# A change to a kernel

A Trainium2 kernel in raw Bass. Each change is traced through the code before it is run; then its result is given, and at the end why.

## The inputs

From the reference program:

~~~python
D_MODEL = 1024
BATCH = 1
SEQ = 1024
DEPTH = 2
CHUNK = 64
Q_BLOCK = 128
F32 = jnp.float32
HEAD_DIM = 64
N_HEADS_SB = 8
N_HEADS_FOX = 8
FORGET_BIAS = 3.0
N_HEADS_DSA = 16
DSA_LATENT = 192
DSA_ROPE = 64
DSA_KEY_DIM = DSA_ROPE + DSA_LATENT
DSA_V_HEAD = 64
IDX_HEADS = 16
IDX_DIM = 64
IDX_TOPK = 256
IDX_SCALE = (IDX_HEADS * IDX_DIM) ** -0.5
ROPE_THETA = 500000.0
D_FF = 2816
CONV_WIDTH = 3
LN_EPS = 1e-5
ALPHA = (2 * DEPTH) ** 0.25
BETA = (8 * DEPTH) ** -0.25
W_IN_AB = 3 * (N_HEADS_SB + N_HEADS_FOX) * HEAD_DIM + N_HEADS_FOX
W_IN_C = N_HEADS_DSA * DSA_KEY_DIM + DSA_ROPE + DSA_LATENT + IDX_HEADS * IDX_DIM + IDX_DIM + IDX_HEADS
kernel_name = 'hybrid_stickbreak_fox_dsa_convffn'
_drawn_inputs = setup_inputs
def setup_inputs(seed: int = 0) -> dict:
    key = jax.random.key(seed)
    ks = jax.random.split(key, 32)
    nrm = lambda k, shape, scale: jax.random.normal(k, shape, F32) * scale
    offsets = jax.random.randint(ks[1], (BATCH, 1), 0, 4096, dtype=jnp.int32)
    positions = (offsets + jnp.arange(SEQ, dtype=jnp.int32)[None, :]).astype(jnp.int32)
    inp = {'x': nrm(ks[0], (BATCH, SEQ, D_MODEL), 1.0), 'positions': positions}
    d_in = D_MODEL ** -0.5
    inp['l0_w_in'] = nrm(ks[2], (D_MODEL, W_IN_AB), d_in)
    inp['l0_b_f'] = FORGET_BIAS + nrm(ks[3], (N_HEADS_FOX,), 0.1)
    inp['l0_w_o'] = nrm(ks[4], (D_MODEL, D_MODEL), d_in * BETA)
    inp['l0_ln1_g'] = 1.0 + nrm(ks[5], (D_MODEL,), 0.02)
    inp['l0_ln1_b'] = nrm(ks[6], (D_MODEL,), 0.02)
    inp['l0_w_up'] = nrm(ks[7], (D_MODEL, 2 * D_FF), d_in)
    inp['l0_conv_w'] = nrm(ks[8], (CONV_WIDTH, D_FF), CONV_WIDTH ** -0.5)
    inp['l0_conv_b'] = nrm(ks[9], (D_FF,), 0.02)
    inp['l0_w_down'] = nrm(ks[10], (D_FF, D_MODEL), D_FF ** -0.5 * BETA)
    inp['l0_ln2_g'] = 1.0 + nrm(ks[11], (D_MODEL,), 0.02)
    inp['l0_ln2_b'] = nrm(ks[12], (D_MODEL,), 0.02)
    inp['l1_w_in'] = nrm(ks[13], (D_MODEL, W_IN_C), d_in)
    inp['l1_w_uv'] = nrm(ks[14], (N_HEADS_DSA, DSA_LATENT, DSA_V_HEAD), DSA_LATENT ** -0.5)
    inp['l1_w_o'] = nrm(ks[15], (N_HEADS_DSA * DSA_V_HEAD, D_MODEL), (N_HEADS_DSA * DSA_V_HEAD) ** -0.5 * BETA)
    inp['l1_ln1_g'] = 1.0 + nrm(ks[16], (D_MODEL,), 0.02)
    inp['l1_ln1_b'] = nrm(ks[17], (D_MODEL,), 0.02)
    inp['l1_w_up'] = nrm(ks[18], (D_MODEL, 2 * D_FF), d_in)
    inp['l1_conv_w'] = nrm(ks[19], (CONV_WIDTH, D_FF), CONV_WIDTH ** -0.5)
    inp['l1_conv_b'] = nrm(ks[20], (D_FF,), 0.02)
    inp['l1_w_down'] = nrm(ks[21], (D_FF, D_MODEL), D_FF ** -0.5 * BETA)
    inp['l1_ln2_g'] = 1.0 + nrm(ks[22], (D_MODEL,), 0.02)
    inp['l1_ln2_b'] = nrm(ks[23], (D_MODEL,), 0.02)
    return inp
def setup_inputs(seed=0):
    import zlib
    import numpy as np
    out = dict(_drawn_inputs(seed))
    spreads = {}
    factors = {'l0_b_f': 64.0,
     'l0_conv_b': 8.0,
     'l0_ln2_g': 2.688,
     'l1_ln1_g': 2.785,
     'l1_ln1_b': 2.782,
     'l1_conv_b': 8.0,
     'l1_ln2_g': 7.971,
     'l1_ln2_b': 8.211}
    for name, (base, spread) in spreads.items():
        noise = np.random.default_rng([zlib.crc32(name.encode()), seed]).standard_normal(out[name].shape)
        drawn = base * np.exp(spread * noise) if base else spread * noise
        out[name] = __import__('jax').numpy.asarray(drawn.astype(out[name].dtype))
    for name, factor in factors.items():
        out[name] = (out[name] * factor).astype(out[name].dtype)
    return out
~~~

## The kernel

This version passes the check below. Parts that the changes do not touch are left out, as marked.

~~~python
import numpy as np
from contextlib import ExitStack
import concourse.bass as bass
from concourse import mybir
F32 = mybir.dt.float32
BF16 = mybir.dt.bfloat16
I32 = mybir.dt.int32
ALU = mybir.AluOpType
ACT = mybir.ActivationFunctionType
AX = mybir.AxisListType
P = 128
D_MODEL = 1024
SEQ = 1024
DEPTH = 2
KT = D_MODEL // P
TB = SEQ // P
HALF = SEQ // 2
CHUNK = 64
HEAD_DIM = 64
N_SB = 8
N_FOX = 8
N_PAIRS = (N_SB + N_FOX) // 2
# ... lines 23 to 29 left out
IDX_SCALE = float(IDX_HEADS * IDX_DIM) ** -0.5
SB_SCALE = float(HEAD_DIM) ** -0.5
# ... lines 32 to 37 left out
MASKED = -1e30
HIDDEN_SCORE = -1e38
TAKEN_SCORE = -3e38
SLOTS = 4
# ... lines 42 to 54 left out
def trailing(pair, slot, kind, prev, lag, after_turn=None):
# ... lines 56 to 62 left out
def wait_if(eng, semaphore, value):
    if not isinstance(value, int) or value > 0:
        eng.wait_ge(semaphore, value)
# ... lines 66 to 73 left out
        self.base, self.used_base = dict(uses), dict(used)
        self.order, self.per_iter = [], {s: 0 for s in range(SLOTS)}
        for slot, _ in pieces:
# ... lines 77 to 90 left out
def program(nc, t_in, out):
    with ExitStack() as ctx:
# ... lines 93 to 99 left out
        class Room:
            def __init__(self, at):
                self.at = at
            def __call__(self, name, shape, dt):
                t = sb(name, shape, dt, self.at)
                self.at += (int(np.prod(shape[1:])) * (2 if dt == BF16 else 4) + 31) // 32 * 32
                return t
# ... lines 107 to 115 left out
        ident = keep("ident", [P, P], F32)
        ident_b = keep("ident_b", [P, P], BF16)
        mask_strict = keep("mask_strict", [P, P], BF16)
        mask_causal = keep("mask_causal", [P, P], BF16)
# ... lines 120 to 126 left out
        tiny = keep("tiny", [P, 8], F32)
        ones = keep("ones", [P, 1], F32)
# ... lines 129 to 133 left out
        xt_hi = wroom("xt_hi", [P, KT, SEQ], BF16)
        xt_lo = wroom("xt_lo", [P, KT, SEQ], BF16)
# ... lines 136 to 138 left out
        ps = ctx.enter_context(nc.psum_tensor("ps", [P, 8, 512], F32))
        def banks(b):
            return ps[:, b:b + 2, :].rearrange("p a n -> p (a n)")
# ... lines 142 to 148 left out
        feed_qkv = Feed(uses, used, lambda n, i: t_in["l0_qkv"][3 * i + n], [(0, 1024), (1, 1024), (2, 1024)],
                        N_PAIRS, counted=False)
# ... lines 151 to 159 left out
        feed_o0 = strips("l0_o", 4, 2)
# ... lines 161 to 175 left out
        def load_first(sp, feed):
            for n in range(len(feed.pieces)):
                if feed.order[n] == 0:
                    load_piece(sp, feed, n, 0)
        def load_rest(sp, feed):
            for n in range(len(feed.pieces)):
                if feed.order[n] > 0:
                    load_piece(sp, feed, n, 0)
            if feed.iters > 1:
                with sp.Fori(1, feed.iters) as i:
                    for n in range(len(feed.pieces)):
                        load_piece(sp, feed, n, i)
        def split_piece(pool, feed, n, i):
            slot, cols = feed.pieces[n]
            pool.wait_ge(w_loaded[slot], 16 * (feed.use(n, i) + 1))
            pool.wait_ge(w_used[slot], feed.used(n, i))
            pool.tensor_tensor(w_hi[slot][:, 0:cols], w_stage[slot][:, 0:cols], ones[:, 0:1].to_broadcast([P, cols]),
                               ALU.mult).then_inc(w_cast[slot], 1)
            pool.wait_ge(w_cast[slot], feed.use(n, i) + 1)
            pool.tensor_tensor(w_lo[slot][:, 0:cols], w_stage[slot][:, 0:cols], w_hi[slot][:, 0:cols],
                               ALU.subtract).then_inc(w_split[slot], 1)
        def split_first(pool, feed, ns=range(SLOTS)):
            for n in range(len(feed.pieces)):
                if feed.order[n] == 0 and feed.slot(n) in ns:
                    split_piece(pool, feed, n, 0)
        def split_rest(pool, feed):
            for n in range(len(feed.pieces)):
                if feed.order[n] > 0:
                    split_piece(pool, feed, n, 0)
            if feed.iters > 1:
                with pool.Fori(1, feed.iters) as i:
                    for n in range(len(feed.pieces)):
                        split_piece(pool, feed, n, i)
        def products(pe, feed, n, i, bank, act_hi, act_lo, k0, k1, first, last):
            slot = feed.slot(n)
            pe.wait_ge(w_split[slot], feed.use(n, i) + 1)
            for k in range(k0, k1):
                wh = w_hi[slot][:, (k - k0) * P:(k - k0 + 1) * P]
                wl = w_lo[slot][:, (k - k0) * P:(k - k0 + 1) * P]
                for m, (w, a) in enumerate(((wh, act_hi), (wh, act_lo), (wl, act_hi))):
                    for h in range(2):
                        mm = pe.matmul(ps[:, bank + h, :], w, a[:, k, h * HALF:(h + 1) * HALF],
                                       start=(first and k == k0 and m == 0),
                                       stop=(last and k == k1 - 1 and m == 2))
            mm.then_inc(w_used[slot], 1)
        def product_part(pe, feed, n, h, ks):
            slot, bank = feed.slot(n), 2 * n
            for k in ks:
                wh, wl = w_hi[slot][:, k * P:(k + 1) * P], w_lo[slot][:, k * P:(k + 1) * P]
                for m, (w, a) in enumerate(((wh, xt_hi), (wh, xt_lo), (wl, xt_hi))):
# ... lines 226 to 239 stand in the diff
        wf_lo = room("wf_lo", [P, KT, 8], BF16)
        gate_b = room("gate_b", [8, 1], F32)
# ... lines 242 to 252 stand in the diff
        s_xh, s_xl = sem("xt_hi_written"), sem("xt_lo_written")
        s_const = sem("const_step")
# ... lines 255 to 260 stand in the diff
        pi_b = float(np.floor(rest * 2 ** 17) / 2 ** 17)
# ... lines 262 to 392 stand in the diff
        score_z = [low(f"score_z{b}", [P, SEQ], F32) for b in range(2)]
        soft_a = [low(f"soft_a{b}", [P, SEQ], F32) for b in range(2)]
        prob = [low(f"prob{b}", [P, SEQ], F32) for b in range(2)]
        assert low.at <= arena
        room = Room(arena)
        mix_hi = room("mix_hi", [P, KT, SEQ], BF16)
        mix_lo = room("mix_lo", [P, KT, SEQ], BF16)
        prob += [room(f"prob{b}", [P, SEQ], F32) for b in range(2, 4)]
        z_at += [room.at, room.at + 4 * KB]
        score_z += [room(f"score_z{b}", [P, SEQ], F32) for b in range(2, 4)]
# ... lines 403 to 408 stand in the diff
        s_sfree = sem("score_bank_read")
        s_r, s_ab, s_e, s_ln, s_sc, s_sub = [sem(n) for n in
            ("relu_ready", "abs_ready", "exp_ready", "log1p_ready", "suffix_ready", "exponent_ready")]
        s_mx, s_nm, s_ri = sem("max_ready"), sem("neg_max_ready"), sem("inverse_ready")
        s_ph = sem("prob_hi_written")
        s_wsb, s_wfox = sem("sb_weights_ready"), sem("fox_weights_ready")
        s_pv, s_oh, s_ol = sem("pv_ready"), sem("mix_hi_written"), sem("mix_lo_written")
# ... lines 416 to 439 stand in the diff
                    mm.then_inc(s_pj, 1)
        def proj_slot(pe, slot, pair):
            for e, slots in enumerate(half_slots):
                if slot in slots:
                    at, of = slots.index(slot), len(slots)
                    proj_half(pe, e, pair, range((8 * at + of - 1) // of, (8 * at + 8 + of - 1) // of))
        def proj_ends(slot, pair, project, first):
# ... lines 447 to 462 stand in the diff
            if e == 4:
# ... lines 464 to 470 stand in the diff
            wait_if(dve, s_qk, STEPS * (pair - 1) + 8 * (hh + 1))
            dve.wait_ge(s_pjl, 6 * pair + 4)
            rows = slice(hh * HEAD_DIM, (hh + 1) * HEAD_DIM)
            for dst, src in ((q_hi, nq_hi), (q_lo, nq_lo), (k_hi, nk_hi), (k_lo, nk_lo)):
                dve.tensor_copy(dst[rows, :], src[rows, :]).then_inc(s_cur, 1)
        def make_current_v(dve, hh, pair):
            wait_if(dve, s_pv, 4 * (pair - 1) + 2 * (hh + 1))
            dve.wait_ge(s_pjl, 6 * pair + 6)
            cols = slice(hh * HEAD_DIM, (hh + 1) * HEAD_DIM)
            for dst, src in ((v_hi, nv_hi), (v_lo, nv_lo)):
                dve.tensor_copy(dst[:, :, cols], src[:, :, cols]).then_inc(s_curv, 1)
        def batch_list(t):
            i, at = query_block(t), batches_through(t) - (2 if query_block(t) >= 4 else 1)
            if i < 4:
                return [(at, 0, i + 1)]
            return [(at, 0, 4), (at + 1, 4, i - 3)]
        def group_end(t):
            return t % 8 // 4 if t % 4 == 3 else None
        class Turning:
            def __init__(self, tag, prob, parts, pt_hi, pt_lo, group_done):
# ... lines 491 to 493 left out
                self.hi = sem(f"{tag}_turned_hi")
                self.lo = sem(f"{tag}_turned_lo")
                assert BATCHES % 2 == 0
            def turn(self, pe, pair, t, weights, ready, in_parts):
                pe.wait_ge(weights, ready)
                for n, j0, m in batch_list(t):
                    wait_if(pe, self.lo, BATCHES * pair + n - 1)
# ... lines 501 to 527 left out
        parts0 = [[sb(f"prob_{n}{b}", [P, SEQ], BF16, z_at[b] + 2 * KB * a) for a, n in enumerate(("hi", "lo"))]
                  for b in range(4)]
# ... lines 530 to 537 left out
        def pair_tensor(pe, pair, kind, prev, project):
            for slot in slots_of(kind, prev, 5):
                if kind:
# ... lines 541 to 548 left out
                    for c in range(0, n, 512):
# ... lines 550 to 555 left out
                        for m, (a, b) in enumerate(parts):
                            mm = pe.matmul(bank[:, 0:w], a, b, start=(m == 0), stop=(m == 2 and kind == "sb" and not ends))
                        if kind == "fox":
                            mm = pe.matmul(bank[:, 0:w], pick_now[:, hh, :], cum_rows[:, c:c + w],
                                           start=False, stop=not ends)
                        if ends:
                            mask = mask_strict if kind == "sb" else mask_causal
                            mm = pe.matmul(bank[:, w - P:w], ident_b[:, :], mask[:, :], start=False, stop=True)
                    mm.then_inc(s_qk, 1)
                    if project:
                        proj_slot(pe, slot, pair + 1)
                for part, cuts in enumerate((((0, 3), (0, 1)), ((3, TB), (1, TB // 2)))):
# ... lines 568 to 571 left out
                    hh, g = group // 2, group % 2
                    if g == 0 and part == 0:
                        pe.wait_ge(s_curv, 4 * p + 2 * (hh + 1))
                    if part == 0:
                        pe.wait_ge(turning.lo, BATCHES * p + batches_through(4 * group + 3))
                        wait_if(pe, s_ol, 4 * p + group)
                    for j in range(*cuts[g]):
                        qs = max(0, j - 4) * P if g == 0 else j * P
                        ends = j == (TB, TB // 2)[g] - 1
                        for m, (v, pt) in enumerate(((v_hi, pt_hi), (v_lo, pt_hi), (v_hi, pt_lo))):
                            mm = pe.matmul(ps[hh * 64:hh * 64 + 64, 7, qs:512], v[:, j, hh * 64:hh * 64 + 64],
                                           pt[g][:, j, qs:512], start=(j == 0 and m == 0),
                                           stop=(ends and m == 2), skip_group_check=True)
# ... lines 585 to 590 stand in the diff
                    turning.turn(pe, p, t, s_wfox, STEPS * (p - N_SB // 2) + t + 1, True)
        def mix_views(group, pair):
            hh, g = group // 2, group % 2
            rows, cols = slice(hh * 64, hh * 64 + 64), slice((1 - g) * 512, (1 - g) * 512 + 512)
            return mix_hi[rows, pair, cols], mix_lo[rows, pair, cols], ps[rows, 7, :]
        def pair_scalar(act, pair, kind, prev, project):
            own = pair - N_SB // 2
            for slot in slots_of(kind, prev, 5):
                t, n = slot, (query_block(slot) + 1) * P
                for e, p in proj_ends(slot, pair, project, prev is None) if kind else ():
# ... lines 601 to 606 stand in the diff
                    p, group = found
                    hi, _, src = mix_views(group, p)
                    act.wait_ge(s_pv, 4 * p + group + 1)
                    act.activation(hi, src, ACT.Copy).then_inc(s_oh, 1)
                if kind == "sb":
                    act.wait_ge(s_qk, STEPS * pair + t + 1)
                    wait_if(act, s_sub, STEPS * pair + t - 3)
                    act.activation(score_z[t % 4][:, 0:n], banks(2 * (t % 2))[:, 0:n], ACT.Copy,
                                   scale=SB_SCALE).then_inc(s_sfree, 1)
                two_back, p2, t2 = trailing(pair, slot, kind, prev, 2)
                n2 = (query_block(t2) + 1) * P
                if two_back == "fox":
                    act.wait_ge(s_ri, STEPS * (p2 - N_SB // 2) + t2 + 1)
                    wait_if(act, turning.made, turning.prob_free(p2, t2))
                    act.activation(parts0[t2 % 4][0][:, 0:n2], prob[t2 % 4][:, 0:n2], ACT.Copy,
                                   scale=row_inv[:, t2 % 4:t2 % 4 + 1]).then_inc(s_ph, 1)
                if kind == "fox":
                    act.wait_ge(s_nm, STEPS * (pair - N_SB // 2) + t + 1)
# ... lines 625 to 629 left out
                    act.activation(prob[t % 4][:, 0:n], banks(2 * (t % 2))[:, 0:n], ACT.Exp, scale=SB_SCALE,
                                   bias=neg_max[:, t % 4:t % 4 + 1],
# ... lines 632 to 634 left out
                if one_back == "sb":
                    act.wait_ge(s_ab, STEPS * p1 + t1 + 1)
                    act.activation(soft, soft, ACT.Exp, scale=-1.0).then_inc(s_e, 1)
                if two_back == "sb":
                    w = prob[t2 % 4][:, 0:n2]
                    act.wait_ge(s_sub, STEPS * p2 + t2 + 1)
                    act.activation(w, w, ACT.Exp).then_inc(s_wsb, 1)
# ... lines 642 to 701 left out
        def split_qkv_hi(pool, n, pair):
            pool.wait_ge(w_loaded[n], 16 * (feed_qkv.use(n, pair) + 1))
            pool.wait_ge(s_pj, 6 * (pair - 1) + 2 * (n + 1))
            pool.tensor_tensor(w_hi[n][:, :], w_stage[n][:, :], ones[:, 0:1].to_broadcast([P, KT * P]),
                               ALU.mult).then_inc(w_cast[n], 1)
        def split_qkv_lo(pool, n, pair):
            pool.wait_ge(w_cast[n], feed_qkv.use(n, pair) + 1)
            pool.tensor_tensor(w_lo[n][:, :], w_stage[n][:, :], w_hi[n][:, :], ALU.subtract).then_inc(w_split[n], 1)
        def pair_gpsimd_sb(pool, pair):
            for t in range(STEPS):
                n = (query_block(t) + 1) * P
                pool.wait_ge(s_sc, STEPS * pair + t + 1)
                pool.tensor_tensor(prob[t % 4][:, 0:n], score_z[t % 4][:, 0:n], prob[t % 4][:, 0:n],
                                   ALU.subtract).then_inc(s_sub, 1)
                if t == 2:
                    split_qkv_hi(pool, 2, pair + 1)
                elif t == 3:
                    split_qkv_lo(pool, 2, pair + 1)
                elif t in (6, 11):
                    split_qkv_hi(pool, t // 11, pair + 2)
                elif t in (7, 12):
                    split_qkv_lo(pool, t // 12, pair + 2)
        def pick_head(pool, pair, hh):
            if not isinstance(pair, int) or pair > N_SB // 2:
                pool.wait_ge(s_qk, STEPS * (pair - 1) + 8 * (hh + 1))
            pool.tensor_copy(pick_now[:, hh:hh + 1, :],
                             cum_pick[:, bass.ds(2 * (pair - N_SB // 2) + hh, 1), :]).then_inc(s_pick, 1)
        def all_pairs(eng, each):
            first_fox = N_SB // 2
            each(eng, 0, "sb", None, True)
            with eng.Fori(1, first_fox) as pair:
                each(eng, pair, "sb", "sb", True)
            each(eng, first_fox, "fox", "sb", True)
            with eng.Fori(first_fox + 1, N_PAIRS - 1) as pair:
# ... lines 736 to 815 stand in the diff
            body = len(feed.pieces) // pps
            room = Room(free_at)
            yt = [room(f"yt{b}_{tag}", [P, SEQ], F32) for b in range(2)]
# ... lines 819 to 829 left out
            def sync_program(sp):
                if load_x is not None:
                    sp.dma_start(x_res[:, :, :], load_x).then_inc(s_x, 16)
                load_rest(sp, feed)
# ... lines 834 to 844 left out
            def gpsimd_program(pool):
# ... lines 846 to 849 left out
                for b in range(TB):
                    pool.wait_ge(s_g, b + 1)
                    pool.tensor_tensor(x_res[:, b, :], x_res[:, b, :], b_rows[:, :], ALU.add).then_inc(s_b, 1)
# ... lines 853 to 1053 left out
        room = Room(arena)
# ... lines 1055 to 1093 left out
            def _(sp):
                for t, tab in ((0, rope_i), (2, rope_q)):
                    for c in range(2):
                        rows = P if t == 0 else ROPE
                        sp.dma_start(tab[c][0:rows, :], tables[t + c][0:rows, :]).then_inc(s_tl5, 16)
                load_rest(sp, feed_small)
                load_first(sp, feed_qidx)
                load_rest(sp, feed_qidx)
                load_first(sp, feed_q)
            @block.gpsimd
            def _(pool):
                split_rest(pool, feed_small)
                split_first(pool, feed_qidx)
                split_rest(pool, feed_qidx)
                split_first(pool, feed_q)
# ... lines 1109 to 1255 left out
        room = Room(after_score)
# ... lines 1257 to 1297 left out
            def _(pe):
                for r in range(4):
                    products(pe, feed_q, r, 0, 2 * r, xt_hi, xt_lo, 0, KT, True, True)
                with pe.Fori(1, feed_q.iters) as i:
                    for r in range(4):
                        pe.wait_ge(s_cp, 4 * i + r - 3)
                        products(pe, feed_q, r, i, 2 * r, xt_hi, xt_lo, 0, KT, True, True)
# ... lines 1305 to 1372 left out
        room = Room(arena + 8 * KB + 2 * TB * LATENT * 2 + (sum(span) * 2 + 31) // 32 * 32)
# ... lines 1374 to 1601 left out
            def _(pe):
                all_latent_pairs(pe, latent_tensor)
            @block.scalar
            def _(act):
                all_latent_pairs(act, latent_scalar)
            @block.vector
            def _(dve):
                all_latent_pairs(dve, latent_vector)
# ... lines 1610 to 1616 left out
def tiles(w, cols=P):
# ... lines 1618 to 1679 left out
    arrays, t_in = {}, {}
    for name, v in d.items():
        arrays[f"in_{name}"] = v
        t_in[name] = nc.dram_tensor(f"in_{name}", v.shape, mybir.dt.from_np(v.dtype), kind="ExternalInput").ap()
# ... lines 1684 to 1687 left out
~~~

## The check

Each version is built for the chip and then run in the instruction-level simulator with its race detector on. The run must end, and the outputs must be finite and agree with the reference within bounds. A version can fail by a data race, a semaphore race, a deadlock, NaN or inf, wrong values, a read of memory that it has not written, or a refusal by the build. The simulator fills memory that was never written with NaN and refuses most reads of bytes that still belong to an earlier tile.

## Change 1, to the kernel above

~~~diff
--- before.py
+++ after.py
@@ -226,14 +226,32 @@
                     mm = pe.matmul(ps[:, bank + h, :], w, a[:, k, h * HALF:(h + 1) * HALF],
                                    start=(k == 0 and m == 0), stop=(k == KT - 1 and m == 2))
             return mm
+        def phase(sync, gpsimd, tensor, scalar, vector):
+            return dict(sync=sync, gpsimd=gpsimd, tensor=tensor, scalar=scalar, vector=vector)
+        def run_phases(*phases):
+            with nc.Block() as block:
+                @block.sync
+                def _(sp):
+                    for p in phases:
+                        p["sync"](sp)
+                @block.gpsimd
+                def _(pool):
+                    for p in phases:
+                        p["gpsimd"](pool)
+                @block.tensor
+                def _(pe):
+                    for p in phases:
+                        p["tensor"](pe)
+                @block.scalar
+                def _(act):
+                    for p in phases:
+                        p["scalar"](act)
+                @block.vector
+                def _(dve):
+                    for p in phases:
+                        p["vector"](dve)
         room = Room(arena)
         xt_f = room("xt_f", [P, KT, SEQ], F32)
-        pos_i = room("pos_i", [P, SEQ], I32)
-        pos_f = room("pos_f", [P, SEQ], F32)
-        angle = room("angle", [P, SEQ], F32)
-        turns = room("turns", [P, SEQ], F32)
-        rope_c = room("rope_c", [P, SEQ], F32)
-        rope_s = room("rope_s", [P, SEQ], F32)
         rope_rows = room("rope_rows", [P, 4], F32)
         wf_f = room("wf_f", [P, KT, 8], F32)
         wf_hi = room("wf_hi", [P, KT, 8], BF16)
@@ -242,11 +260,11 @@
         low = Room(res_at)
         cum_rows = low("cum_rows", [96, SEQ], BF16)
         cum_pick = low("cum_pick", [96, N_FOX, P], BF16)
-        gate_x = low("gate_x", [8, SEQ], F32)
-        gate_a = low("gate_a", [8, SEQ], F32)
-        gate_m = low("gate_m", [8, SEQ], F32)
-        gate_c = low("gate_c", [8, SEQ], F32)
-        gate_p = low("gate_p", [8, SEQ], BF16)
+        gate_x = room("gate_x", [8, SEQ], F32)
+        gate_a = room("gate_a", [8, SEQ], F32)
+        gate_m = room("gate_m", [8, SEQ], F32)
+        gate_c = room("gate_c", [8, SEQ], F32)
+        gate_p = room("gate_p", [8, SEQ], BF16)
         tables = nc.dram_tensor("rope_tables", (4, P, SEQ), F32, kind="Internal").ap()
         s_pos, s_wf = sem("pos_loaded"), sem("wf_loaded")
         s_xt = [sem(f"xt_loaded{k}") for k in range(KT)]
@@ -255,6 +273,7 @@
         s_wfh, s_wfl = sem("wf_hi_written"), sem("wf_lo_written")
         s_tab, s_sin, s_tabst = sem("table_step"), sem("table_sin"), sem("table_stored")
         s_gmm, s_gact, s_gdve = sem("gate_product"), sem("gate_act"), sem("gate_dve")
+        CONST_STEPS, GATE_STEPS = 14, 10
         inv_2pi = float(np.float32(1 / (2 * np.pi)))
         pi_a = 6.28125
         rest = 2 * np.pi - pi_a
@@ -262,131 +281,92 @@
         pi_c = float(np.float32(rest - pi_b))
         magic = 1.5 * 2 ** 23
         pi_max = 3.1415925
-        with nc.Block() as block:
-            @block.sync
-            def _(sp):
-                sp.dma_start(pos_i[:, :], t_in["positions"]).then_inc(s_pos, 16)
-                sp.dma_start(rope_rows[:, :], t_in["rope_rows"]).then_inc(s_pos, 16)
-                for k in range(0, KT, 2):
-                    sp.dma_start(xt_f[:, k, :], t_in["xt"][:, k, :]).then_inc(s_xt[k], 16)
-                load_first(sp, feed_qkv)
-                for t in range(2):
-                    for c in range(2):
-                        sp.wait_ge(s_tab, 11 * t + (10 if c == 0 else 11))
-                        sp.dma_start(tables[2 * t + c], (rope_c if c == 0 else rope_s)[:, :]).then_inc(s_tabst, 16)
-                sp.wait_ge(s_tabst, 64)
-            @block.scalar
-            def _(act):
-                act.dma_start(wf_f[:, :, :], t_in["l0_wf"]).then_inc(s_wf, 16)
-                act.dma_start(gate_b[:, :], t_in["l0_bf"]).then_inc(s_wf, 16)
-                for k in range(1, KT, 2):
-                    act.dma_start(xt_f[:, k, :], t_in["xt"][:, k, :]).then_inc(s_xt[k], 16)
-                for t in range(2):
-                    act.wait_ge(s_tab, 11 * t + 8)
-                    if t:
-                        act.wait_ge(s_tabst, 32)
-                    act.activation(rope_s[:, :], angle[:, :], ACT.Sin).then_inc(s_sin, 1)
-                    act.activation(rope_c[:, :], angle[:, :], ACT.Sin, scale=0.5).then_inc(s_sin, 1)
-                for k in range(KT):
-                    act.wait_ge(s_xt[k], 16)
-                    act.activation(xt_hi[:, k, :], xt_f[:, k, :], ACT.Copy).then_inc(s_xh, 1)
-                act.preload_act_table_set("natural_log_exp_and_others")
-                act.wait_ge(s_gmm, 1)
-                act.wait_ge(s_wf, 32)
-                act.activation(gate_x[:, :], banks(0)[0:8, :], ACT.Identity, bias=gate_b[:, 0:1]).then_inc(s_gact, 1)
-                act.wait_ge(s_gact, 1)
-                act.activation(gate_a[:, :], gate_x[:, :], ACT.Abs).then_inc(s_gact, 1)
-                act.wait_ge(s_gact, 2)
-                act.activation(gate_a[:, :], gate_a[:, :], ACT.Exp, scale=-1.0).then_inc(s_gact, 1)
-                act.wait_ge(s_gact, 3)
-                act.activation(gate_a[:, :], gate_a[:, :], ACT.Ln, bias=1.0).then_inc(s_gact, 1)
-            @block.gpsimd
-            def _(pool):
-                steps = 0
-                def done(ins):
-                    nonlocal steps
-                    steps += 1
-                    ins.then_inc(s_const, 1)
-                done(pool.memset(ident[:, :], 0.0))
-                done(pool.memset(ident_b[:, :], 0.0))
-                done(pool.memset(mask_strict[:, :], 0.0))
-                done(pool.memset(mask_causal[:, :], 0.0))
-                done(pool.memset(cum_pick[:, :, :], 0.0))
-                done(pool.memset(cum_rows[:, :], 0.0))
-                done(pool.memset(ones[:, :], 1.0))
-                pool.wait_ge(s_const, 7)
-                for m in (ident, ident_b):
-                    done(pool.affine_select(out=m[:, :], in_=m[:, :], compare_op=ALU.not_equal, fill=1.0,
-                                            base=0, pattern=[[-1, P]], channel_multiplier=1))
-                done(pool.affine_select(out=mask_strict[:, :], in_=mask_strict[:, :], compare_op=ALU.is_gt,
-                                        fill=MASKED, base=0, pattern=[[-1, P]], channel_multiplier=1))
-                done(pool.affine_select(out=mask_causal[:, :], in_=mask_causal[:, :], compare_op=ALU.is_ge,
-                                        fill=MASKED, base=0, pattern=[[-1, P]], channel_multiplier=1))
-                for r in range(3):
-                    done(pool.affine_select(out=cum_pick[:, :, :], in_=cum_pick[:, :, :],
-                                            compare_op=ALU.not_equal, fill=-1.0 / SB_SCALE, base=-32 * r,
-                                            pattern=[[-1, N_FOX], [0, P]], channel_multiplier=1))
-                    pool.wait_ge(s_const, steps)
-                pool.wait_ge(s_wf, 32)
-                pool.tensor_copy(wf_hi[:, :, :], wf_f[:, :, :]).then_inc(s_wfh, 1)
-                pool.wait_ge(s_wfh, 1)
-                pool.tensor_tensor(wf_lo[:, :, :], wf_f[:, :, :], wf_hi[:, :, :], ALU.subtract).then_inc(s_wfl, 1)
-                split_piece(pool, feed_qkv, 0, 0)
-                split_piece(pool, feed_qkv, 1, 0)
-                split_piece(pool, feed_qkv, 2, 0)
-            @block.tensor
-            def _(pe):
-                pe.wait_ge(s_wfl, 1)
-                for k in range(KT):
-                    pe.wait_ge(s_xl, k + 1)
-                    for h in range(2):
-                        for m, (w, a) in enumerate(((wf_hi, xt_hi), (wf_hi, xt_lo), (wf_lo, xt_hi))):
-                            mm = pe.matmul(ps[0:8, h, :], w[:, k, :], a[:, k, h * HALF:(h + 1) * HALF],
-                                           start=(k == 0 and m == 0), stop=(k == KT - 1 and m == 2))
-                mm.then_inc(s_gmm, 1)
-            @block.vector
-            def _(dve):
-                dve.wait_ge(s_pos, 32)
-                step = 0
-                def then(ins):
-                    nonlocal step
-                    step += 1
-                    ins.then_inc(s_tab, 1)
-                    dve.wait_ge(s_tab, step)
-                for t in range(2):
-                    if t == 0:
-                        then(dve.tensor_copy(pos_f[:, :], pos_i[:, :]))
-                    else:
-                        then(dve.tensor_copy(tiny[:, 0:1], rope_rows[:, 0:1]))
-                    then(dve.tensor_scalar(angle[:, :], pos_f[:, :], rope_rows[:, 2 * t:2 * t + 1], None, ALU.mult))
-                    then(dve.tensor_scalar(turns[:, :], angle[:, :], inv_2pi, magic, ALU.mult, ALU.add))
-                    then(dve.tensor_scalar(turns[:, :], turns[:, :], -magic, None, ALU.add))
-                    for c in (pi_a, pi_b, pi_c):
-                        then(dve.scalar_tensor_tensor(angle[:, :], turns[:, :], -c, angle[:, :], ALU.mult, ALU.add))
-                    then(dve.tensor_scalar(angle[:, :], angle[:, :], pi_max, -pi_max, ALU.min, ALU.max))
-                    dve.wait_ge(s_sin, 2 * t + 2)
-                    then(dve.tensor_tensor(rope_c[:, :], rope_c[:, :], rope_c[:, :], ALU.mult))
-                    then(dve.tensor_scalar(rope_c[:, :], rope_c[:, :], -2.0, 1.0, ALU.mult, ALU.add))
-                    then(dve.tensor_scalar(rope_s[:, :], rope_s[:, :], rope_rows[:, 2 * t + 1:2 * t + 2], None, ALU.mult))
-                for k in range(KT):
-                    dve.wait_ge(s_xh, k + 1)
-                    dve.tensor_tensor(xt_lo[:, k, :], xt_f[:, k, :], xt_hi[:, k, :], ALU.subtract).then_inc(s_xl, 1)
-                gstep = 0
-                def gthen(ins):
-                    nonlocal gstep
-                    gstep += 1
-                    ins.then_inc(s_gdve, 1)
-                    dve.wait_ge(s_gdve, gstep)
-                dve.wait_ge(s_gact, 1)
-                gthen(dve.tensor_scalar(gate_m[:, :], gate_x[:, :], 0.0, None, ALU.min))
-                dve.wait_ge(s_gact, 4)
-                gthen(dve.tensor_tensor_scan(gate_c[:, :], gate_m[:, :], gate_a[:, :], 0.0, ALU.add, ALU.subtract))
-                dve.wait_ge(s_const, 6)
-                for r in range(3):
-                    gthen(dve.tensor_copy(gate_p[:, :], gate_c[:, :]))
-                    gthen(dve.tensor_copy(cum_rows[32 * r:32 * r + 8, :], gate_p[:, :]))
-                    if r < 2:
-                        gthen(dve.tensor_tensor(gate_c[:, :], gate_c[:, :], gate_p[:, :], ALU.subtract))
+        def start_sync(sp):
+            for k in range(0, KT, 2):
+                sp.dma_start(xt_f[:, k, :], t_in["xt"][:, k, :]).then_inc(s_xt[k], 16)
+            load_first(sp, feed_qkv)
+            sp.dma_start(pos_i[:, :], t_in["positions"]).then_inc(s_pos, 16)
+            sp.dma_start(rope_rows[:, :], t_in["rope_rows"]).then_inc(s_pos, 16)
+        def start_scalar(act):
+            act.dma_start(wf_f[:, :, :], t_in["l0_wf"]).then_inc(s_wf, 16)
+            act.dma_start(gate_b[:, :], t_in["l0_bf"]).then_inc(s_wf, 16)
+            for k in range(1, KT, 2):
+                act.dma_start(xt_f[:, k, :], t_in["xt"][:, k, :]).then_inc(s_xt[k], 16)
+            for k in range(KT):
+                act.wait_ge(s_xt[k], 16)
+                act.activation(xt_hi[:, k, :], xt_f[:, k, :], ACT.Copy).then_inc(s_xh, 1)
+            act.preload_act_table_set("natural_log_exp_and_others")
+            act.wait_ge(s_gmm, 1)
+            act.wait_ge(s_wf, 32)
+            act.activation(gate_x[:, :], banks(0)[0:8, :], ACT.Identity, bias=gate_b[:, 0:1]).then_inc(s_gact, 1)
+            act.wait_ge(s_gact, 1)
+            act.activation(gate_a[:, :], gate_x[:, :], ACT.Abs).then_inc(s_gact, 1)
+            act.wait_ge(s_gact, 2)
+            act.activation(gate_a[:, :], gate_a[:, :], ACT.Exp, scale=-1.0).then_inc(s_gact, 1)
+            act.wait_ge(s_gact, 3)
+            act.activation(gate_a[:, :], gate_a[:, :], ACT.Ln, bias=1.0).then_inc(s_gact, 1)
+        def start_gpsimd(pool):
+            steps = 0
+            def done(ins):
+                nonlocal steps
+                steps += 1
+                ins.then_inc(s_const, 1)
+            done(pool.memset(ident[:, :], 0.0))
+            done(pool.memset(ident_b[:, :], 0.0))
+            done(pool.memset(mask_strict[:, :], 0.0))
+            done(pool.memset(mask_causal[:, :], 0.0))
+            done(pool.memset(cum_pick[:, :, :], 0.0))
+            done(pool.memset(cum_rows[:, :], 0.0))
+            done(pool.memset(ones[:, :], 1.0))
+            pool.wait_ge(s_const, 7)
+            for m in (ident, ident_b):
+                done(pool.affine_select(out=m[:, :], in_=m[:, :], compare_op=ALU.not_equal, fill=1.0,
+                                        base=0, pattern=[[-1, P]], channel_multiplier=1))
+            done(pool.affine_select(out=mask_strict[:, :], in_=mask_strict[:, :], compare_op=ALU.is_gt,
+                                    fill=MASKED, base=0, pattern=[[-1, P]], channel_multiplier=1))
+            done(pool.affine_select(out=mask_causal[:, :], in_=mask_causal[:, :], compare_op=ALU.is_ge,
+                                    fill=MASKED, base=0, pattern=[[-1, P]], channel_multiplier=1))
+            for r in range(3):
+                done(pool.affine_select(out=cum_pick[:, :, :], in_=cum_pick[:, :, :],
+                                        compare_op=ALU.not_equal, fill=-1.0 / SB_SCALE, base=-32 * r,
+                                        pattern=[[-1, N_FOX], [0, P]], channel_multiplier=1))
+                pool.wait_ge(s_const, steps)
+            pool.wait_ge(s_wf, 32)
+            pool.tensor_copy(wf_hi[:, :, :], wf_f[:, :, :]).then_inc(s_wfh, 1)
+            pool.wait_ge(s_wfh, 1)
+            pool.tensor_tensor(wf_lo[:, :, :], wf_f[:, :, :], wf_hi[:, :, :], ALU.subtract).then_inc(s_wfl, 1)
+            split_piece(pool, feed_qkv, 0, 0)
+            split_piece(pool, feed_qkv, 1, 0)
+            split_piece(pool, feed_qkv, 2, 0)
+        def start_tensor(pe):
+            pe.wait_ge(s_wfl, 1)
+            for k in range(KT):
+                pe.wait_ge(s_xl, k + 1)
+                for h in range(2):
+                    for m, (w, a) in enumerate(((wf_hi, xt_hi), (wf_hi, xt_lo), (wf_lo, xt_hi))):
+                        mm = pe.matmul(ps[0:8, h, :], w[:, k, :], a[:, k, h * HALF:(h + 1) * HALF],
+                                       start=(k == 0 and m == 0), stop=(k == KT - 1 and m == 2))
+            mm.then_inc(s_gmm, 1)
+        def start_vector(dve):
+            for k in range(KT):
+                dve.wait_ge(s_xh, k + 1)
+                dve.tensor_tensor(xt_lo[:, k, :], xt_f[:, k, :], xt_hi[:, k, :], ALU.subtract).then_inc(s_xl, 1)
+            gstep = 0
+            def gthen(ins):
+                nonlocal gstep
+                gstep += 1
+                ins.then_inc(s_gdve, 1)
+                dve.wait_ge(s_gdve, gstep)
+            dve.wait_ge(s_gact, 1)
+            gthen(dve.tensor_scalar(gate_m[:, :], gate_x[:, :], 0.0, None, ALU.min))
+            dve.wait_ge(s_gact, 4)
+            gthen(dve.tensor_tensor_scan(gate_c[:, :], gate_m[:, :], gate_a[:, :], 0.0, ALU.add, ALU.subtract))
+            dve.wait_ge(s_const, 6)
+            for r in range(3):
+                gthen(dve.tensor_copy(gate_p[:, :], gate_c[:, :]))
+                gthen(dve.tensor_copy(cum_rows[32 * r:32 * r + 8, :], gate_p[:, :]))
+                if r < 2:
+                    gthen(dve.tensor_tensor(gate_c[:, :], gate_c[:, :], gate_p[:, :], ALU.subtract))
         low = Room(res_at + 4 * KB)
         pick_now = low("pick_now", [96, 2, P], BF16)
         z_at = [low.at, low.at + 4 * KB]
@@ -403,6 +383,10 @@
         q_hi, q_lo, k_hi, k_lo = [room(n, [P, SEQ], BF16) for n in ("q_hi", "q_lo", "k_hi", "k_lo")]
         nq_hi, nq_lo, nk_hi, nk_lo = [room(n, [P, SEQ], BF16) for n in ("nq_hi", "nq_lo", "nk_hi", "nk_lo")]
         v_hi, v_lo, nv_hi, nv_lo = [room(n, [P, TB, P], BF16) for n in ("v_hi", "v_lo", "nv_hi", "nv_lo")]
+        scratch = Room(room.at)
+        pos_i = scratch("pos_i", [P, SEQ], I32)
+        pos_f, angle, turns, rope_c, rope_s = [scratch(n, [P, SEQ], F32) for n in
+            ("pos_f", "angle", "turns", "rope_c", "rope_s")]
         pt_hi = [room("pt_hi0", [P, TB, 512], BF16), room("pt_hi1", [P, TB // 2, 512], BF16)]
         pt_lo = [room("pt_lo0", [P, TB, 512], BF16), room("pt_lo1", [P, TB // 2, 512], BF16)]
         s_qk = sem("scores_ready")
@@ -416,24 +400,28 @@
         s_pj, s_pjh, s_pjl = sem("projected"), sem("proj_hi_written"), sem("proj_lo_written")
         s_cur, s_curv, s_pick = sem("qk_current"), sem("v_current"), sem("pick_current")
         half_slots = [(0, 1), (2, 3, 4), (5, 6, 7), (8, 9), (10, 11, 12), (13, 14, 15)]
+        def proj_bank(e, pair):
+            return 2 + e if isinstance(pair, int) and pair == 0 else 4
         def proj_half(pe, e, pair, units):
-            n = e // 2
+            n, bank = e // 2, proj_bank(e, pair)
+            first = isinstance(pair, int) and pair == 0
             for u in units:
                 if u == 0:
                     if e % 2 == 0:
                         pe.wait_ge(w_split[n], feed_qkv.use(n, pair) + 1)
-                    wait_if(pe, s_pjl, 6 * pair + e)
+                    if not first:
+                        pe.wait_ge(s_pjl, 6 * pair + e)
                 if e < 4:
                     h = e % 2
                     wh, wl = w_hi[n][:, u * P:(u + 1) * P], w_lo[n][:, u * P:(u + 1) * P]
                     for m, (w, a) in enumerate(((wh, xt_hi), (wh, xt_lo), (wl, xt_hi))):
-                        mm = pe.matmul(ps[:, 4, :], w, a[:, u, h * HALF:(h + 1) * HALF],
+                        mm = pe.matmul(ps[:, bank, :], w, a[:, u, h * HALF:(h + 1) * HALF],
                                        start=(u == 0 and m == 0), stop=(u == KT - 1 and m == 2))
                 else:
                     b = 4 * (e - 4) + u // 2
                     for k in range(u % 2 * 4, u % 2 * 4 + 4):
                         for m, (a, w) in enumerate(((xt_hi, w_hi), (xt_lo, w_hi), (xt_hi, w_lo))):
-                            mm = pe.matmul(ps[:, 4, b % 4 * P:(b % 4 + 1) * P], a[:, k, b * P:(b + 1) * P],
+                            mm = pe.matmul(ps[:, bank, b % 4 * P:(b % 4 + 1) * P], a[:, k, b * P:(b + 1) * P],
                                            w[n][:, k * P:(k + 1) * P],
                                            start=(k == 0 and m == 0), stop=(k == KT - 1 and m == 2))
                 if u == 7:
@@ -447,16 +435,16 @@
             if slot == 0 and not first:
                 return [(5, pair)]
             return [(e, pair + 1) for e, slots in enumerate(half_slots) if project and slots[-1] + 1 == slot]
-        def proj_dst(e):
+        def proj_dst(e, pair):
             if e < 4:
                 hi, lo = ((nq_hi, nq_lo), (nk_hi, nk_lo))[e // 2]
                 cols = slice(e % 2 * HALF, (e % 2 + 1) * HALF)
-                return hi[:, cols], lo[:, cols], ps[:, 4, :]
+                return hi[:, cols], lo[:, cols], ps[:, proj_bank(e, pair), :]
             hv = e - 4
             return (nv_hi[:, 4 * hv:4 * hv + 4, :], nv_lo[:, 4 * hv:4 * hv + 4, :],
-                    ps[:, 4, :].rearrange("p (b n) -> p b n", b=4))
+                    ps[:, proj_bank(e, pair), :].rearrange("p (b n) -> p b n", b=4))
         def proj_evac_hi(act, e, pair):
-            hi, _, src = proj_dst(e)
+            hi, _, src = proj_dst(e, pair)
             act.wait_ge(s_pj, 6 * pair + e + 1)
             if e == 0:
                 wait_if(act, s_cur, 8 * pair)
@@ -464,7 +452,7 @@
                 wait_if(act, s_curv, 4 * pair)
             act.activation(hi, src, ACT.Copy).then_inc(s_pjh, 1)
         def proj_evac_lo(dve, e, pair):
-            hi, lo, src = proj_dst(e)
+            hi, lo, src = proj_dst(e, pair)
             dve.wait_ge(s_pjh, 6 * pair + e + 1)
             dve.tensor_tensor(lo, src, hi, ALU.subtract).then_inc(s_pjl, 1)
         def make_current_qk(dve, hh, pair):
@@ -585,6 +573,8 @@
                     if part == 1:
                         mm.then_inc(s_pv, 1)
                 kind_then, p, t = trailing(pair, slot, kind, prev, None, 0)
+                if prev is None and kind_then and t == 0:
+                    pe.wait_ge(s_pjl, 6)
                 if kind_then == "sb":
                     turning.turn(pe, p, t, s_wsb, STEPS * p + t + 1, False)
                 elif kind_then == "fox":
@@ -601,6 +591,8 @@
                     proj_evac_hi(act, e, p)
                 turned, p, at = trailing(pair, slot, kind, prev, None, 1)
                 if turned:
+                    if prev is None and at == 0:
+                        act.wait_ge(s_tabst, 64)
                     turning.write_hi(act, p, at)
                 found = group_in(slot, 4, pair, kind, prev)
                 if found:
@@ -736,80 +728,102 @@
                 each(eng, pair, "fox", "fox", True)
             each(eng, N_PAIRS - 1, "fox", "fox", False)
             each(eng, N_PAIRS, None, "fox", False)
-        with nc.Block() as block:
-            @block.sync
-            def _(sp):
-                load_rest(sp, feed_qkv)
-                load_first(sp, feed_o0)
-            @block.gpsimd
-            def _(pool):
+        def rotary_angles(dve, t):
+            def then(ins, step):
+                ins.then_inc(s_tab, 1)
+                dve.wait_ge(s_tab, 11 * t + step)
+            if t == 0:
+                dve.wait_ge(s_pos, 32)
+                then(dve.tensor_copy(pos_f[:, :], pos_i[:, :]), 1)
+            else:
+                then(dve.tensor_copy(tiny[:, 0:1], rope_rows[:, 0:1]), 1)
+            then(dve.tensor_scalar(angle[:, :], pos_f[:, :], rope_rows[:, 2 * t:2 * t + 1], None, ALU.mult), 2)
+            then(dve.tensor_scalar(turns[:, :], angle[:, :], inv_2pi, magic, ALU.mult, ALU.add), 3)
+            then(dve.tensor_scalar(turns[:, :], turns[:, :], -magic, None, ALU.add), 4)
+            for n, c in enumerate((pi_a, pi_b, pi_c)):
+                then(dve.scalar_tensor_tensor(angle[:, :], turns[:, :], -c, angle[:, :], ALU.mult, ALU.add), 5 + n)
+            then(dve.tensor_scalar(angle[:, :], angle[:, :], pi_max, -pi_max, ALU.min, ALU.max), 8)
+        def rotary_sines(act, t):
+            act.wait_ge(s_tab, 11 * t + 8)
+            if t:
+                act.wait_ge(s_tabst, 32)
+            act.activation(rope_s[:, :], angle[:, :], ACT.Sin).then_inc(s_sin, 1)
+            act.activation(rope_c[:, :], angle[:, :], ACT.Sin, scale=0.5).then_inc(s_sin, 1)
+        def rotary_finish(dve, t):
+            dve.wait_ge(s_sin, 2 * t + 2)
+            dve.tensor_tensor(rope_c[:, :], rope_c[:, :], rope_c[:, :], ALU.mult).then_inc(s_tab, 1)
+            dve.wait_ge(s_tab, 11 * t + 9)
+            dve.tensor_scalar(rope_c[:, :], rope_c[:, :], -2.0, 1.0, ALU.mult, ALU.add).then_inc(s_tab, 1)
+            dve.tensor_scalar(rope_s[:, :], rope_s[:, :], rope_rows[:, 2 * t + 1:2 * t + 2], None,
+                              ALU.mult).then_inc(s_tab, 1)
+        def rotary_store(act, t):
+            act.wait_ge(s_tab, 11 * t + 11)
+            for c, tab in enumerate((rope_c, rope_s)):
+                act.dma_start(tables[2 * t + c], tab[:, :]).then_inc(s_tabst, 16)
+        def heads_sync(sp):
+            load_rest(sp, feed_qkv)
+            load_first(sp, feed_o0)
+            sp.wait_ge(s_tabst, 64)
+        def heads_gpsimd(pool):
+            for n in range(2):
+                split_qkv_hi(pool, n, 1)
+                split_qkv_lo(pool, n, 1)
+            for hh in range(2):
+                pick_head(pool, N_SB // 2, hh)
+            with pool.Fori(0, N_SB // 2) as pair:
+                pair_gpsimd_sb(pool, pair)
+            with pool.Fori(N_SB // 2, N_PAIRS - 2) as pair:
+                split_qkv_hi(pool, 2, pair + 1)
+                split_qkv_lo(pool, 2, pair + 1)
                 for n in range(2):
-                    split_qkv_hi(pool, n, 1)
-                    split_qkv_lo(pool, n, 1)
-                for hh in range(2):
-                    pick_head(pool, N_SB // 2, hh)
-                with pool.Fori(0, N_SB // 2) as pair:
-                    pair_gpsimd_sb(pool, pair)
-                with pool.Fori(N_SB // 2, N_PAIRS - 2) as pair:
-                    split_qkv_hi(pool, 2, pair + 1)
-                    split_qkv_lo(pool, 2, pair + 1)
-                    for n in range(2):
-                        split_qkv_hi(pool, n, pair + 2)
-                        split_qkv_lo(pool, n, pair + 2)
-                        pick_head(pool, pair + 1, n)
-                split_qkv_hi(pool, 2, N_PAIRS - 1)
-                split_qkv_lo(pool, 2, N_PAIRS - 1)
-                for hh in range(2):
-                    pick_head(pool, N_PAIRS - 1, hh)
-                split_first(pool, feed_o0, (3,))
-                pool.wait_ge(s_pj, 6 * N_PAIRS)
-                split_first(pool, feed_o0, (0, 1, 2))
-            @block.tensor
-            def _(pe):
-                for e in range(6):
-                    proj_half(pe, e, 0, range(8))
-                all_pairs(pe, pair_tensor)
-            @block.scalar
-            def _(act):
-                act.preload_act_table_set("natural_log_exp_and_others")
-                for e in range(6):
-                    proj_evac_hi(act, e, 0)
-                all_pairs(act, pair_scalar)
-            @block.vector
-            def _(dve):
-                for e in range(4):
-                    proj_evac_lo(dve, e, 0)
-                for hh in range(2):
-                    make_current_qk(dve, hh, 0)
-                for e in range(4, 6):
-                    proj_evac_lo(dve, e, 0)
-                for hh in range(2):
-                    make_current_v(dve, hh, 0)
-                all_pairs(dve, pair_vector)
-        def phase(sync, gpsimd, tensor, scalar, vector):
-            return dict(sync=sync, gpsimd=gpsimd, tensor=tensor, scalar=scalar, vector=vector)
-        def run_phases(*phases):
-            with nc.Block() as block:
-                @block.sync
-                def _(sp):
-                    for p in phases:
-                        p["sync"](sp)
-                @block.gpsimd
-                def _(pool):
-                    for p in phases:
-                        p["gpsimd"](pool)
-                @block.tensor
-                def _(pe):
-                    for p in phases:
-                        p["tensor"](pe)
-                @block.scalar
-                def _(act):
-                    for p in phases:
-                        p["scalar"](act)
-                @block.vector
-                def _(dve):
-                    for p in phases:
-                        p["vector"](dve)
+                    split_qkv_hi(pool, n, pair + 2)
+                    split_qkv_lo(pool, n, pair + 2)
+                    pick_head(pool, pair + 1, n)
+            split_qkv_hi(pool, 2, N_PAIRS - 1)
+            split_qkv_lo(pool, 2, N_PAIRS - 1)
+            for hh in range(2):
+                pick_head(pool, N_PAIRS - 1, hh)
+            split_first(pool, feed_o0, (3,))
+            pool.wait_ge(s_pj, 6 * N_PAIRS)
+            split_first(pool, feed_o0, (0, 1, 2))
+        def heads_tensor(pe):
+            for e in range(6):
+                proj_half(pe, e, 0, range(8))
+            pe.wait_ge(s_gact, 1)
+            pe.wait_ge(s_gdve, GATE_STEPS)
+            pe.wait_ge(s_const, CONST_STEPS)
+            all_pairs(pe, pair_tensor)
+        def heads_scalar(act):
+            rotary_sines(act, 0)
+            proj_evac_hi(act, 0, 0)
+            proj_evac_hi(act, 1, 0)
+            rotary_store(act, 0)
+            proj_evac_hi(act, 2, 0)
+            rotary_sines(act, 1)
+            proj_evac_hi(act, 3, 0)
+            act.preload_act_table_set("natural_log_exp_and_others")
+            proj_evac_hi(act, 4, 0)
+            rotary_store(act, 1)
+            proj_evac_hi(act, 5, 0)
+            all_pairs(act, pair_scalar)
+        def heads_vector(dve):
+            rotary_angles(dve, 0)
+            proj_evac_lo(dve, 0, 0)
+            proj_evac_lo(dve, 1, 0)
+            rotary_finish(dve, 0)
+            proj_evac_lo(dve, 2, 0)
+            rotary_angles(dve, 1)
+            proj_evac_lo(dve, 3, 0)
+            for hh in range(2):
+                make_current_qk(dve, hh, 0)
+            rotary_finish(dve, 1)
+            proj_evac_lo(dve, 4, 0)
+            proj_evac_lo(dve, 5, 0)
+            for hh in range(2):
+                make_current_v(dve, hh, 0)
+            all_pairs(dve, pair_vector)
+        run_phases(phase(start_sync, start_gpsimd, start_tensor, start_scalar, start_vector),
+                   phase(heads_sync, heads_gpsimd, heads_tensor, heads_scalar, heads_vector))
         def back_and_norm(tag, feed, act_hi, act_lo, cuts, names, free_at, next_feed, load_x=None, final=None,
                           after=None, meanwhile=None):
             pps = len(cuts)
~~~

### Trace

1. The hunks in order.
- `phase` and `run_phases` move up. `pos_i` to `rope_s` leave `room`.
- The `gate_*` tiles move from `low` to `room`. `CONST_STEPS, GATE_STEPS = 14, 10` appear.
- The first block becomes `start_*` functions without the rotary work. The position loads follow `load_first`.
- `scratch` places the rotary tiles over `pt_hi`/`pt_lo`.
- `proj_bank` gives pair 0 banks 2 to 7. `proj_half`, `proj_dst` and both evacuations use it.
- `pair_tensor` adds a wait on `s_pjl` 6. `pair_scalar` adds one on `s_tabst` 64.
- The rotary work becomes four helpers (`s_tab`, `s_sin`, `s_tabst`), interleaved with pair 0's evacuations. Both phases run in one `Block`, so the barrier between them is gone.

2. Addresses from `arena`. Start tiles:
- `xt_f` 0 to 32 KB.
- `rope_rows` 32 B, `wf_f` 256, `wf_hi` 128, `wf_lo` 128, `gate_b` 32: 576 B from 32 KB.
- `gate_x`, `gate_a`, `gate_m`, `gate_c`, 4 KB each, up to 48 KB+576.
- `gate_p` up to 50 KB+576.

Heads tiles:
- `mix_hi`, `mix_lo` 0 to 32 KB; `prob[2]`, `prob[3]` to 40 KB; `score_z[2]`, `score_z[3]` to 48 KB.
- `q_hi` 48 to 50, `q_lo` 50 to 52, the other q/k tiles to 64, the v tiles to 72.
- `pt_hi` 72 to 84, `pt_lo` 84 to 96.

Six 4 KB scratch tiles cover exactly 72 to 96 KB, so no new space is needed and no start tile is touched.

3. Is `xt_f` still live when `mix_hi` is written? Its last reader is the Vector subtract that raises `s_xl` to 8. `start_tensor` waits `s_xl, k + 1` up to 8, and the mix writes wait on `s_pv`, raised by later PE work. Ordered.

4. The 576 B and the gate tiles under `prob[2]`, `prob[3]` and `score_z[2]`, `score_z[3]`. The `wf` tiles are read by Pool before `s_wfl`, and by PE before `s_gmm`. Scalar reads `gate_b` and `gate_x` itself. Vector reads `gate_a`, `gate_m` and `gate_c` in gate steps. Gate steps: min 1, scan 2, then 3+3+2 = 10, matching `GATE_STEPS`. PE waits `s_gdve, GATE_STEPS` before any score, and Scalar's writes to `score_z[t % 4]` wait on `s_qk`. That closes Vector's reads against Scalar's writes.

`rope_rows` is last read in `rotary_finish(dve, 1)`, whose last increment makes `s_tab` 22. Scalar passes `act.wait_ge(s_tab, 11 * t + 11)` = 22 in `rotary_store(act, 1)` before `all_pairs`, so its heads writes follow. Vector's own writes to `prob[2]` need Scalar's results of that pair first.

5. `gate_c` and `gate_p` run into `q_hi` and `q_lo`, which Vector writes in `make_current_qk`. Each gate step is followed by `dve.wait_ge(s_gdve, gstep)`, so all ten have completed on the same engine by then.

6. Low area: `cum_rows` 2 KB and `cum_pick` 8·128·2 = 2 KB fill `res_at` to +4 KB. `pick_now` starts at +4 KB, where `gate_x` used to lie. Pool's early `pick_head` would have clobbered it, but the gate tiles have moved away. `cum_pick` is complete for Pool through `pool.wait_ge(s_const, steps)`, ending at 14.

7. Constants without the barrier: 7 memsets + 2 + 2 + 3 = 14, matching `CONST_STEPS`. PE waits for it before `all_pairs`, so `ident`, the masks and `cum_pick` are ready. A Vector or Scalar reader in the heads steps comes after `s_qk`, hence after that wait. `cum_rows` is covered by `s_gdve` 10. Pool's reads of `ones` follow `pool.wait_ge(s_const, 7)`.

8. PSUM. The gate product sits in banks 0 and 1 and Scalar reads `banks(0)` late. Does pair 0 meet it? `2 + e` gives 2, 3, 4, 5, 6, 7, each written once, so the dropped `s_pjl` wait protects nothing within pair 0. Scores at t=0 use banks 0 and 1, after `pe.wait_ge(s_gact, 1)`, which the gate read raises.

Scores at t=1 use banks 2 and 3. Slot 0 first runs `proj_slot(pe, slot, pair + 1)`, where pair 1, e=0, u=0 waits `s_pjl, 6`. All six evacuations are then finished, Vector's reads last and Scalar's before them through `s_pjh`. That also frees bank 4, the turning banks and bank 7, even before the added wait. Bank 7 now holds stale V data with written bits set. The first PV matmul has `start` at j=0, m=0 with `qs` = 0, covering 512 columns, so it overwrites. The Trainium skill's PSUM page says such a matmul clears the whole bank on its quadrants.

9. Do producer and evacuator agree on the bank? `proj_bank` tests for an int equal to 0. PE, `proj_evac_hi` and `proj_evac_lo` all pass 0 for pair 0. `proj_ends` gives `(5, pair)` only if `not first`, so pair 0 never takes it; pair 1 in the loop is symbolic, and 4 and 7 are non-zero ints: bank 4 on each side.

10. Rotary counts, t=0: angles take `s_tab` to 8, sines give `s_sin` 2, finish gives 9, 10, 11. t=1: 12 to 19, then `s_sin` 4, then 20 to 22. The helpers wait on 12..19, 20 and 22, as counted. `rope_c` is squared, waited at 9 (20), then scaled; the `rope_s` op touches another tile.

Hazards: `angle` is rewritten for t=1 after Vector saw `s_sin` 2. `rope_s` and `rope_c` are rewritten by Scalar after `s_tabst` 32. Only two stores, 32 in all, have been issued by then, so no later DMA can fill that count. The DMA sources are read after `s_tab` 11 or 22. `rope_rows` and `pos_i` are guarded by `dve.wait_ge(s_pos, 32)`, the sum of both loads.

11. Scratch against `pt_hi`/`pt_lo`. `write_hi` on Scalar for the first batch follows `act.wait_ge(s_tabst, 64)`: 4 stores of 16, all issued. That implies Vector finished with `pos_f`, `angle` and `turns`. The body of `write_lo` is left out; it subtracts the hi part, so it must follow `turning.hi` and is ordered too. Pair 0's `prev` is None, so the guard fires at its t=0.

12. Could the interleaving lock?
- Scalar `sines(0)` needs Vector `angles(0)`, which needs only DMAs.
- `evac_hi` 0, 1 need PE. PE needs the weight splits, and no `s_pjl`.
- `store(0)` needs `finish(0)`, behind `evac_lo` 0, 1: satisfied.
- `evac_hi` 2 frees `evac_lo` 2, then `angles(1)`, then `sines(1)`.
- `evac_hi` 3 frees `evac_lo` 3 and the current q/k copies; for pair 0 their `s_qk` wait is -16+8 or 0, so skipped.
- `finish(1)` has `s_sin` 4; `store(1)` then sees 22.
- `evac_hi` 5 and `evac_lo` 4, 5 follow.

No cycle appears. In the start phase Scalar waits for `s_gmm`, which needs `s_xl` 8, and Vector gives that before any gate wait.

13. Weights across the lost barrier. Pool overwrites `w_hi[n]` for pair 1 after `s_pj` reaches 2(n+1), when PE's two halves are done. `load_piece` is left out, but it already reuses stages inside a loop with no barrier.

14. Tables and names. `Sin` now follows a preload of another set. The Trainium skill's ScalarE page says a load is placed before every activation that needs one, and `Copy` is in every set. `preload_act_table_set` is called again before the first Exp of the heads. `pos_i` and `rope_c` are closure names, bound before `run_phases` runs.

15. No fault was found. The riskiest new access is the rotary scratch under `pt_hi`/`pt_lo`, closed by `act.wait_ge(s_tabst, 64)`. Next are banks 2 to 7 for pair 0, closed by the `s_pjl` 6 wait in slot 0. What is left is unseen lines and table handling. The forecast is that the version should pass.

Verdict before the run: it passes the check (chance of passing: 86 in 100).

### Result

The version passed the check.

## Why change 1 passed

A near version failed with a data race:

~~~text
RaceCondition: Single-core race (core 0)
WRITE(pick_now_90) without proper synchronization with prior op READ(gate_x_85) which is Activation instruction #16, but this WRITE is only synchronized with Activation instructions through #14.
Prior Instruction I-4133 : ACT Activation wait:S[gate_act]>=1 out=[dt.float32@gate_a_86_set:[[1024, 8], [1, 1024]]] in=[dt.float32@gate_x_85_set:[[1024, 8], [1, 1024]], 0, 1, 0] func=ActivationFunctionType.Abs  update:S[gate_act]++1
Current Instruction I-251 :  PL TensorCopy out=[dt.bfloat16@pick_now_90_set:[[256, 96], [1, 128]]] in=[dt.bfloat16@cum_pick_84_set:[[1024, 96], [1, 128]]]  update:S[pick_current]++1
~~~

From that version to this one:

~~~diff
--- before.py
+++ after.py
@@ -261,9 +261,9 @@
         cum_rows = low("cum_rows", [96, SEQ], BF16)
         cum_pick = low("cum_pick", [96, N_FOX, P], BF16)
-        gate_x = low("gate_x", [8, SEQ], F32)
-        gate_a = low("gate_a", [8, SEQ], F32)
-        gate_m = low("gate_m", [8, SEQ], F32)
-        gate_c = low("gate_c", [8, SEQ], F32)
-        gate_p = low("gate_p", [8, SEQ], BF16)
+        gate_x = room("gate_x", [8, SEQ], F32)
+        gate_a = room("gate_a", [8, SEQ], F32)
+        gate_m = room("gate_m", [8, SEQ], F32)
+        gate_c = room("gate_c", [8, SEQ], F32)
+        gate_p = room("gate_p", [8, SEQ], BF16)
         tables = nc.dram_tensor("rope_tables", (4, P, SEQ), F32, kind="Internal").ap()
         s_pos, s_wf = sem("pos_loaded"), sem("wf_loaded")
~~~

The easiest place to break was the low area once the barrier between start and heads went. `cum_rows` and `cum_pick` are 2 KB each, so a `gate_x` taken from `low` would begin at `res_at + 4 * KB`, exactly where `pick_now` begins: 512 bytes per partition shared, on 8 partitions. In `run_phases` Pool goes straight from `start_gpsimd` into `heads_gpsimd`. Before `pick_head` it waits only for weight loads, for splits and for `s_pj` up to 4, which PE raises from pair 0's projections. Those need `xt_hi` and `xt_lo`, not Scalar's gate steps.

The near run shows exactly this: the write of `pick_now_90` (I-251) is ordered with Activation instructions only through #14, while the `Abs` that reads `gate_x_85` (I-4133) is #16. The lines that differ are the gate allocations. `gate_x = room("gate_x", [8, SEQ], F32)` puts the tile past the start tiles, away from `pick_now`. The deciding rule comes from the code and the message: shared bytes that one engine overwrites after another has used them need a wait or a barrier that reaches the last access. In the kernel before the change, where `gate_x` and `pick_now` shared those bytes too, the end of the first `nc.Block()` protected them.

The new places under `prob`, `score_z` and `q_hi`/`q_lo` are reused behind PE's waits on `s_gact` and `s_gdve`, and behind Vector's own gate waits.

On a chip. No chip run of this version is shown, and a pass in the simulator leaves that open.

The trace in hindsight. The forecast was right. Step 6 decided it: it found `pick_now` at the old place of `gate_x` and named the early `pick_head`, which is the near version's race. Steps 2, 4 and 5 close the new place; 576 bytes of small tiles, `gate_x` from 32 KB+576, `gate_p` ending at 50 KB+576, and ten gate steps all recount. Step 4's remark on Vector's writes to `prob[2]`, step 11's on `write_lo` and step 13's on `load_piece` rested on left-out lines; the pass settles them for the simulator only. Step 15 ranked the rotary scratch as the riskiest access, closed by `act.wait_ge(s_tabst, 64)`; no printed run removes that wait, so that risk is not run.

To carry over. When a block boundary between two phases is removed, list every tile of the first phase that shares bytes with a tile of the second, and for each engine that writes early in the second find or add a wait or an explicit drain that reaches the last reader and the last writer in the first, or let the tiles lie apart.
